# A change to a kernel

A Trainium2 kernel in Tile. Each change is traced through the code before it is run; then its result is given, and at the end why.

## The inputs

From the reference program:

~~~python
D_MODEL = 1024
BATCH = 1
SEQ = 512
DEPTH = 1
GRID_W = 64
CTX_LEN = 256
EPS = 1e-6
MLA_HEADS = 8
MLA_NOPE = 64
MLA_ROPE = 32
MLA_V_HEAD = 64
MLA_Q_LORA = 384
MLA_KV_LORA = 256
MLA_WIDTH = MLA_HEADS * MLA_V_HEAD
MLA_SCALE = (MLA_NOPE + MLA_ROPE) ** -0.5
ROPE_AXIS_DIM = MLA_ROPE // 2
ROPE_THETA = 10000.0
Q_BLOCK = 128
GLA_HEADS = 4
GLA_HEAD_K = 128
GLA_HEAD_V = 128
GLA_KEY = GLA_HEADS * GLA_HEAD_K
GLA_VALUE = GLA_HEADS * GLA_HEAD_V
GLA_QSCALE = GLA_HEAD_K ** -0.5
GATE_RANK = 16
GATE_NORM = 16.0
GLA_CHUNK = 64
D_FF = 2816
CONV_W = 3
IN_SPLITS = (MLA_Q_LORA, MLA_KV_LORA, MLA_ROPE, GLA_KEY, GLA_KEY, GLA_VALUE, GLA_VALUE, 2 * GATE_RANK, 2 * D_MODEL)
IN_COLS = sum(IN_SPLITS)
kernel_name = "hybrid_mla_gla_convglu_dit"
_drawn_inputs = setup_inputs
def setup_inputs(seed: int = 0) -> dict:
    key = jax.random.key(seed)
    ks = jax.random.split(key, 24)
    f32 = jnp.float32
    def normal(k, shape, s=1.0):
        return s * jax.random.normal(k, shape, f32)
    def dense(k, shape, fan_in, gain=1.0):
        return normal(k, shape, gain * fan_in ** -0.5)
    def norm_gain(k, shape):
        return 1.0 + normal(k, shape, 0.05)
    return {
        "x": normal(ks[0], (BATCH, SEQ, D_MODEL)),
        "c": normal(ks[1], (BATCH, D_MODEL)),
        "ctx": normal(ks[2], (BATCH, CTX_LEN, D_MODEL)),
        "c_ctx": normal(ks[3], (D_MODEL,)),
        "w_ada": dense(ks[4], (DEPTH, D_MODEL, 6 * D_MODEL), D_MODEL, 0.5),
        "b_ada": normal(ks[5], (DEPTH, 6 * D_MODEL), 0.01),
        "norm1_g": norm_gain(ks[6], (DEPTH, D_MODEL)),
        "w_in": dense(ks[7], (DEPTH, D_MODEL, IN_COLS), D_MODEL),
        "q_norm_g": norm_gain(ks[8], (DEPTH, MLA_Q_LORA)),
        "w_uq": dense(ks[9], (DEPTH, MLA_Q_LORA, MLA_HEADS * (MLA_NOPE + MLA_ROPE)), MLA_Q_LORA),
        "kv_norm_g": norm_gain(ks[10], (DEPTH, MLA_KV_LORA)),
        "w_ukv": dense(ks[11], (DEPTH, MLA_KV_LORA, MLA_HEADS * (MLA_NOPE + MLA_V_HEAD)), MLA_KV_LORA),
        "gla_w_decay": dense(ks[12], (DEPTH, 2, GATE_RANK, GLA_KEY), GATE_RANK),
        "gla_b_decay": normal(ks[13], (DEPTH, 2, GLA_KEY), 0.1),
        "gla_norm_g": norm_gain(ks[14], (DEPTH, GLA_HEAD_V)),
        "w_br_mla": dense(ks[15], (DEPTH, MLA_WIDTH, D_MODEL), MLA_WIDTH),
        "w_br_gla": dense(ks[16], (DEPTH, GLA_VALUE, D_MODEL), GLA_VALUE),
        "w_out": dense(ks[17], (DEPTH, D_MODEL, D_MODEL), D_MODEL),
        "norm2_g": norm_gain(ks[18], (DEPTH, D_MODEL)),
        "w_up": dense(ks[19], (DEPTH, D_MODEL, 2 * D_FF), D_MODEL),
        "conv_w": dense(ks[20], (DEPTH, CONV_W, CONV_W, D_FF), CONV_W * CONV_W),
        "conv_b": normal(ks[21], (DEPTH, D_FF), 0.01),
        "w_down": dense(ks[22], (DEPTH, D_FF, D_MODEL), D_FF),
        "final_g": norm_gain(ks[23], (D_MODEL,)),
    }
def setup_inputs(seed=0):
    import zlib
    import numpy as np
    out = dict(_drawn_inputs(seed))
    spreads = {}
    factors = {'ctx': 3.775,
     'c_ctx': 3.183,
     'b_ada': 5.415,
     'norm1_g': 4.866,
     'q_norm_g': 8.0,
     'w_uq': 4.111,
     'kv_norm_g': 8.0,
     'gla_w_decay': 3.211,
     'gla_b_decay': 8.0,
     'gla_norm_g': 8.0,
     'norm2_g': 3.533,
     'conv_b': 43.178}
    for name, (base, spread) in spreads.items():
        noise = np.random.default_rng([zlib.crc32(name.encode()), seed]).standard_normal(out[name].shape)
        drawn = base * np.exp(spread * noise) if base else spread * noise
        out[name] = jnp.asarray(drawn.astype(out[name].dtype))
    for name, factor in factors.items():
        out[name] = (out[name] * factor).astype(out[name].dtype)
    return out
~~~

## The kernel

This version passes the check below. Parts that the changes do not touch are left out, as marked.

~~~python
from contextlib import ExitStack
import numpy as np
import concourse.bass as bass
import concourse.tile as tile
from concourse import mybir
from concourse._compat import with_exitstack
F32 = mybir.dt.float32
F32R = mybir.dt.float32r
I32 = mybir.dt.int32
AF = mybir.ActivationFunctionType
ALU = mybir.AluOpType
AX = mybir.AxisListType
T = 512
C = 256
D = 1024
KT = 8
# ... lines 17 to 23 left out
ATT_SCALE = 96.0 ** -0.5
GQ_SCALE = 128.0 ** -0.5
CQ, CKV, CKR, CGQ, CGK, CGV, CGR, CLOW, CGA, CGB = (
    0, 384, 640, 672, 1184, 1696, 2208, 2720, 2752, 3776)
ROWS = [("c", 8), ("c_ctx", 8), ("norm1_g", 8), ("b_ada", 48), ("q_norm_g", 3), ("kv_norm_g", 2),
        ("gla_norm_g", 1), ("gla_b_decay", 8), ("norm2_g", 8), ("conv_b", 22)]
ROW0 = {}
_r = 0
for _n, _k in ROWS:
# ... lines 33 to 39 stand in the diff
    ident = np.eye(128, dtype=np.float32)
    twice_diag = np.ones((128, 128), np.float32) + ident
    below = ((i[:, None] % 64) < i[None, :64]).astype(np.float32)
    sel = np.zeros((128, 4), np.float32)
    for n in range(4):
        sel[n::32, n] = 1.0
    t = np.arange(T)
    inv = (np.float32(10000.0) ** (-np.arange(0, 16, 2, dtype=np.float32) / np.float32(16))).astype(np.float32)
    ar = (t // 64).astype(np.float32)[:, None] * inv
    ac = (t % 64).astype(np.float32)[:, None] * inv
    cos = np.concatenate([np.cos(ar), np.cos(ar), np.cos(ac), np.cos(ac)], 1).astype(np.float32)
    sin = np.concatenate([-np.sin(ar), np.sin(ar), -np.sin(ac), np.sin(ac)], 1).astype(np.float32)
    qt = np.zeros((128, T), np.float32)
    qt[0:64] = ATT_SCALE
    qt[64:96] = cos.T * np.float32(ATT_SCALE)
    qt[96:128] = -sin.T * np.float32(ATT_SCALE)
    kt = np.concatenate([cos.T, cos.T, -sin.T, sin.T], 0).astype(np.float32)
    return np.ascontiguousarray(
        np.concatenate([ident, sel, twice_diag, below, qt, kt], 1).astype(np.float32))
NCONST = 128 * 2 + 64 + 4
@with_exitstack
def block_kernel(ctx: ExitStack, tc: tile.TileContext, p, out):
    nc = tc.nc
    pinned, behind = set(), {}
    class Engine:
        def __init__(self, name, eng):
            self.name, self.eng = name, eng
        def __getattr__(self, op):
            fn = getattr(self.eng, op)
# ... lines 69 to 75 left out
    V, A, G, PE, SY = (Engine("V", nc.vector), Engine("A", nc.scalar), Engine("G", nc.gpsimd),
                       Engine("PE", nc.tensor), Engine("SY", nc.sync))
    cnt = [0]
    def tl(pool, shape, dt, tag, bufs=None):
        cnt[0] += 1
        kw = {} if bufs is None else {"bufs": bufs}
        return pool.tile(shape, dt, name=f"{tag}_{cnt[0]}", tag=tag, **kw)
    cpool = ctx.enter_context(tc.tile_pool(name="cpool", bufs=1))
    small = ctx.enter_context(tc.tile_pool(name="small", bufs=2))
    s4 = ctx.enter_context(tc.tile_pool(name="s4", bufs=30))
    st = ctx.enter_context(tc.tile_pool(name="st", bufs=4))
    psp = ctx.enter_context(tc.tile_pool(name="psp", bufs=4, space=bass.MemoryType.PSUM))
# ... lines 88 to 92 left out
    def S4(shape, dt=F32R):
        return tl(s4, shape, dt, "s4")
    def S4f():
        return S4([128, 1024], F32)
    def sm(n, tag, bufs=2):
        return tl(small, [128, n], F32, tag, bufs)
    def raw_tile():
        return tl(st, [128, 1024], F32, "raw", 3)
# ... lines 101 to 104 left out
    def tt(eng, out_, a, b, op):
        return eng.tensor_tensor(out=out_, in0=a, in1=b, op=op)
    def sub(eng, out_, a, b):
        return eng.tensor_tensor(out=out_, in0=a, in1=b, op=ALU.subtract)
    def split(hi, lo, src, eng=None):
        A.copy(hi, src)
        return sub(eng or G, lo, src, f(hi))
    def mm3(o, sh, sl, mh, ml, first, last):
        PE.matmul(o, lhsT=sh, rhs=mh, start=first, stop=False)
        PE.matmul(o, lhsT=sh, rhs=ml, start=False, stop=False)
        return PE.matmul(o, lhsT=sl, rhs=mh, start=False, stop=last)
    def mm(o, a, b, first=True, last=True):
        PE.matmul(o, lhsT=a, rhs=b, start=first, stop=last)
    def k3(t_, k, n):
        return t_[:, 0:k * n].rearrange("p (k n) -> p k n", k=k)
    def grp(ap, a):
        return ap.rearrange("p (a b) -> p a b", a=a)
# ... lines 122 to 125 left out
    def rstd(ss, n, inv_n):
        v, r, t = sm(n, f"rv{n}"), sm(n, f"rr{n}"), sm(n, f"rt{n}")
        V.tensor_scalar(out=v, in0=ss, scalar1=inv_n, scalar2=EPS, op0=ALU.mult, op1=ALU.add)
        V.tensor_scalar(out=r.bitcast(I32), in0=v.bitcast(I32), scalar1=-0.5, scalar2=1597463007.0,
                        op0=ALU.mult, op1=ALU.add)
        V.tensor_scalar(out=v, in0=v, scalar1=-0.5, scalar2=None, op0=ALU.mult)
        for _ in range(3):
# ... lines 133 to 140 left out
    def rstd_exp(ss, n, inv_n, v=None):
        r, t = sm(n, f"rr{n}"), sm(n, f"rt{n}")
        if v is None:
            v = sm(n, f"rv{n}")
            V.tensor_scalar(out=v, in0=ss, scalar1=-0.5 * inv_n, scalar2=-0.5 * EPS, op0=ALU.mult, op1=ALU.add)
        A.activation(r, v, AF.Ln, scale=-2.0)
        A.activation(r, r, AF.Exp, scale=-0.5)
        if n == 1:
            V.tensor_scalar(out=t, in0=r, scalar1=r, scalar2=v, op0=ALU.mult, op1=ALU.mult)
            V.tensor_scalar(out=r, in0=t, scalar1=1.5, scalar2=r, op0=ALU.add, op1=ALU.mult)
        else:
            tt(V, t, r, r, ALU.mult)
            tt(V, t, t, v, ALU.mult)
            V.scalar_tensor_tensor(out=r, in0=t, scalar=1.5, in1=r, op0=ALU.add, op1=ALU.mult)
# ... lines 155 to 161 stand in the diff
    def load_cols(w, c0, n=128, k0=0, k1=KT):
        r = raw_tile()
        load[0] = SY.dma_start(out=k3(r, k1 - k0, n), in_=w[:, k0:k1, c0:c0 + n])
        return r
    def split_w(r, n=1024, eng=None):
        h, l = whl()
        split(h[:, 0:n], l[:, 0:n], r[:, 0:n], eng)
        return h, l
    cst = tl(cpool, [128, NCONST], F32, "cst")
    pcol = tl(cpool, [128, 128], F32, "pcol")
    cwT = tl(cpool, [128, 198], F32, "cwT")
    ident = cst[:, 0:128]
    sel = cst[:, 128:132]
    twice_diag = cst[:, 132:260]
    below = cst[:, 260:324]
    ones = tl(cpool, [128, 1], F32, "ones")
    V.memset(ones, 1.0)
    one_r = tl(cpool, [128, 1], F32R, "one_r")
    V.memset(f(one_r), 1.0)
    csilu = tl(cpool, [128, KT], F32, "csilu")
    modsh2 = tl(cpool, [128, 8], F32, "modsh2")
    modsc2 = tl(cpool, [128, 8], F32, "modsc2")
    b1sc = tl(cpool, [128, 8], F32, "b1sc")
    b2sc = tl(cpool, [128, 8], F32, "b2sc")
    def cols(name, j, n):
# ... lines 187 to 196 stand in the diff
                    V.tensor_scalar(out=acc, in0=r3[:, k, :], scalar1=c_, scalar2=None, op0=ALU.mult)
                else:
# ... lines 199 to 207 stand in the diff
            if k == 0:
                V.tensor_scalar(out=acc, in0=r_[0][:, 0, :], scalar1=c_, scalar2=None, op0=ALU.mult)
            else:
                V.scalar_tensor_tensor(out=acc, in0=r_[k // 4][:, k % 4, :], scalar=c_, in1=acc, op0=ALU.mult,
                                       op1=ALU.add)
    def mod_small(acc, dst, add_cols, mul_cols):
        ps = pb()
        for i in range(2):
            mm(ps[:, i:i + 1], acc[:, i * 128:(i + 1) * 128], ones[:, 0:1])
        tt(V, dst, ps[:, 0:2], add_cols, ALU.add)
        if mul_cols is not None:
            tt(V, dst, dst, mul_cols, ALU.mult)
    def mod_fin(j, acc):
        j2 = 2 * (j % 4)
        if j < 4:
            mod_small(acc, modsh2[:, j2:j2 + 2], cols("b_ada", 24 + j2, 2), None)
        else:
            mod_small(acc, modsc2[:, j2:j2 + 2], b2sc[:, j2:j2 + 2], cols("norm2_g", j2, 2))
    def mp_tile():
        return sm(256, "mp", 2)
    def total(ps, hi, lo):
        for x in (hi, lo):
            mm(ps, one_r.broadcast_to([128, 128]), x, x is hi, x is lo)
    def mod_bcast(acc, dst):
        ps = pb()
        mm(ps[:, 0:256], ones.broadcast_to([128, 128]), acc)
        tt(V, dst, dst, ps[:, 0:256], ALU.add)
    begun, ended = [], [0]
    def mod_begin(tile_, acc=None):
        begun.append(mod_part(3072 + len(begun) * 256, mp_tile() if acc is None else acc, tile_))
# ... lines 238 to 241 left out
    hTh = [S4([128, 2, 512]) for _ in range(4)]
    hTl = [S4([128, 2, 512]) for _ in range(4)]
    cTh, cTl = [], []
    def lat(kt, a=0, n=512):
        return hTh[kt // 2][:, kt % 2, a:a + n], hTl[kt // 2][:, kt % 2, a:a + n]
    def cxt(kt, a=0, n=256):
        return cTh[kt // 4][:, kt % 4, a:a + n], cTl[kt // 4][:, kt % 4, a:a + n]
    def tok(kt, t):
        return lat(kt, t * 128, 128) if t < 4 else cxt(kt, (t - 4) * 128, 128)
    def proj(w, ps, tokens=lat, n=512):
        wh, wl = k3(w[0], 8, 128), k3(w[1], 8, 128)
        for k in range(KT):
# ... lines 254 to 256 left out
    LF = S4([128, 1024])
    lfs = LF[:, 0:768]
    wst = S4([128, 1024])
    oT = [None] * 4
    masks = S4f()
    cstat2, filler = masks[:, 0:512], masks[:, 512:1024]
    cstat = [grp(cstat2[:, 256 * i:256 * i + 256], KT) for i in range(2)]
    with tc.tile_pool(name="e1", bufs=1) as e1:
        def EK(n=768, dt=F32):
            return tl(e1, [128, n], dt, "kT", 4)
# ... lines 267 to 296 stand in the diff
            SY.dma_start(out=xs[t], in_=src)
        def load_wq(k):
            wq_raw.append(EK())
            SY.dma_start(out=wq_raw[k], in_=w_uq[:, k, :])
        def load_wkv(k):
            wkv_raw.append(raw_tile())
            SY.dma_start(out=wkv_raw[k], in_=w_ukv[:, k, :])
        kvw = [[S4([128, 4, 256]) for _ in range(2)] for _ in range(2)]
        wpair = []
        def split_latents(j, parts=(0, 1)):
            r = wraw[j]
# ... lines 308 to 311 left out
            for i in parts:
                (h_, l_), w = both[i]
                if len(parts) == 1 and i == 1:
                    V.tensor_copy(h_, w)
                    sub(G, l_, w, f(h_))
# ... lines 317 to 319 left out
        def split_wq(k):
            r3 = grp(wq_raw[k], 8)
            h_, l_ = whl()
            h3, l3 = grp(h_, 8), grp(l_, 8)
            for (a, b, c) in ((0, 96, 0), (96, 128, 64)):
                A.copy(h3[:, :, a:b], r3[:, :, c:c + b - a])
                sub(V, l3[:, :, a:b], r3[:, :, c:c + b - a], f(h3[:, :, a:b]))
# ... lines 327 to 329 left out
        def split_wkv(s, k):
            if k == 0:
                wkv[s] = (S4([128, 1024]), S4([128, 1024])) if s else whl()
            r4 = wkv_raw[k].rearrange("p (h s d) -> p h s d", h=8, s=2)[:, :, s, :]
            hv, lv = [grp(w[:, k * 512:(k + 1) * 512], 8) for w in wkv[s]]
            A.copy(hv, r4)
            sub(G, lv, r4, f(hv))
        def load_misc():
            src = k3(raw_tile(), 8, 128)
            SY.dma_start(out=src[:, :, 0:32], in_=w_in[:, :, CKR:CKR + 32])
            for x in range(2):
                SY.dma_start(out=src[:, :, 64 + 32 * x:80 + 32 * x], in_=w_in[:, :, CLOW + 16 * x:CLOW + 16 * x + 16])
            return src
        def split_misc(src):
            mh, ml_ = S4([128, 8, 128]), S4([128, 8, 128])
            sw_i = src[:, :, 0:32].rearrange("p k (a s d) -> p k a s d", a=2, s=2)
            sw_o = src[:, :, 32:64].rearrange("p k (a s d) -> p k a s d", a=2, s=2)
            lo_o = src[:, :, 64:128].rearrange("p k (x u d) -> p k x u d", x=2, u=2)
# ... lines 348 to 350 left out
            split(mh, ml_, src, V)
            return mh, ml_
        mr = []
        def misc_copy():
            mr.append(S4f())
            for d in range(2):
                A.copy(mr[0][64 * d:64 * d + 32, 0:512], mps[0][64 + 32 * d:96 + 32 * d, :])
        def misc_parts():
            for d in range(2):
                rw = slice(64 * d, 64 * d + 32)
                G.tensor_copy(lfs[rw, 0:512], mr[0][rw, 0:512])
                sub(G, lfs[64 * d + 32:64 * d + 64, 0:512], mr[0][rw, 0:512], f(lfs[rw, 0:512]))
        def decay_weights():
            r, wd2 = S4f(), S4([128, 2, 512])
            for d in range(2):
                SY.dma_start(out=r[64 * d:64 * d + 16, 0:512], in_=p["gla_w_decay"][0, d])
            for d in range(2):
                yield
                rw = slice(64 * d, 64 * d + 16)
                G.tensor_copy(wd2[rw, 0, :], r[rw, 0:512])
                yield
                sub(G, wd2[rw, 1, :], r[rw, 0:512], f(wd2[rw, 0, :]))
                for n in range(3):
                    SY.dma_start(out=f(wst)[64 * d + 16 * n:64 * d + 16 * n + 16, 512 * d:512 * d + 512],
                                 in_=f(wd2)[rw, n % 2, :])
        junk = tl(e1, [128, 1024], mybir.dt.bfloat16, "ph", 2)
        def squared(t0):
            ss = sm(2, "ssx2")
            for t in range(2):
                A.activation(junk, xs[t0 + t], AF.Square, accum_out=ss[:, t:t + 1])
            return ss
        def normalised(t, a, b):
            V.tensor_scalar(out=xs[t][:, a:b], in0=xs[t][:, a:b], scalar1=rx[t // 2][:, t % 2:t % 2 + 1], scalar2=None,
                            op0=ALU.mult)
        rx = [None, None, None]
        shc, scc = tl(small, [128, 8, 2], F32, "shc", 1), tl(small, [128, 8, 2], F32, "scc", 1)
        two, single = [p2(), p2()], [pb() for _ in range(4)]
        accK, accQ, accR, mp = *two, single[0], single[3]
        kb_ = [accK[:, 0:512], accK[:, 512:1024]]
# ... lines 390 to 397 stand in the diff
                        mm(mp[32 * g:32 * g + 32, 0:128], cstat[i][:, kt, :], ada[j][i][:, kt, :], (i, rnd) == (0, 0),
                           (i, rnd) == (1, 1))
# ... lines 400 to 407 stand in the diff
        tps = [0]
        def columns(j, ctx_, t0, n):
            tps[0] += not ctx_
            tp = (mp if j < 6 else single[2])[:, j % 2 * 256:j % 2 * 256 + 256] if ctx_ else single[1 + tps[0] % 2]
            for t in range(n):
                PE.transpose(tp[:, t * 128:(t + 1) * 128], xs[4 * ctx_ + t0 + t][:, j * 128:(j + 1) * 128], ident)
# ... lines 414 to 421 stand in the diff
        def kv_w(j, k):
            return [kvw[j // 4][i][:, j % 4, k * 128:(k + 1) * 128] for i in range(2)]
        def kv_latents(j, a, b):
            h_, l_ = lat(j, a, b - a)
            for k in range(2):
                mm3(kb_[k][:, a:b], *kv_w(j, k), h_, l_, j == 0 and a == 0, j == 7)
        def q_latents(j, a, b, k0=0, k1=3):
            h_, l_ = lat(j, a, b - a)
            for k in range(k0, k1):
                ws = slice(k * 128, (k + 1) * 128)
                mm3(qb_[k][:, a:b], wj[j][0][:, ws], wj[j][1][:, ws], h_, l_, j == 0 and a == 0, j == 7)
        def fill(ps, n, width=256):
# ... lines 434 to 457 stand in the diff
        V.reciprocal(sc_, se)
        tt(V, csilu, cc[:, 0:8], sc_[:, 0:8], ALU.mult)
# ... lines 460 to 485 stand in the diff
            normalised(t, 0, 256)
        for t in (1, 2):
            normalised(t, 256, 1024)
        tp = columns(0, 0, 2, 2)
        modulated(0, 0, 2, 2, tp)
        rows = modulation(1)
        tp = columns(1, 0, 0, 4)
        kv_latents(0, 256, 512)
        factors(1, rows)
        normalised(3, 256, 1024)
        split_latents(1)
        modulated(1, 0, 0, 4, tp)
        q_latents(0, 256, 512)
        load_ada(2)
        load_w(2)
        load_ada(3)
# ... lines 502 to 511 stand in the diff
                load_ada(5)
                load_w(5)
                load_x(4)
                load_x(5)
                SY.dma_start(out=cst[:, 132:NCONST], in_=p["consts"][:, 132:NCONST])
            elif j == 3:
                load_ada(6)
                load_w(6)
                load_ada(7)
                load_w(7)
            elif j == 4:
                for k in range(2):
                    load_wq(k)
                SY.dma_start(out=qtab, in_=p["consts"][:, NCONST:NCONST + 512])
                SY.dma_start(out=kcos[0:64, :], in_=p["consts"][0:64, NCONST + 512:NCONST + 1024])
                SY.dma_start(out=ksin[0:64, :], in_=p["consts"][64:128, NCONST + 512:NCONST + 1024])
# ... lines 528 to 531 left out
        def context(a, b):
            tp = [columns(kt, 1, 0, 2) for kt in range(a, b)]
            for kt in range(a, b):
                modulated(kt, 1, 0, 2, tp[kt - a])
        mraw_, ssc = [], sm(2, "ssx2")
        for j in range(1, 8):
            n = j + 1
            if n < 8:
                tp = columns(n, 0, 0, 4)
                rows = modulation(n)
            if j in (5, 6):
                for t in (4, 5):
# ... lines 544 to 557 stand in the diff
                factors(n, rows)
                q_latents(j, 0, 512, 0, 2)
                modulated(n, 0, 0, 4, tp)
                if j >= 5:
                    context(2 * j - 10, 2 * j - 8)
                q_latents(j, 0, 512, 2, 3)
            extra_loads(j)
            if j in (3, 4):
                A.activation(junk, xs[j + 1], AF.Square, accum_out=ssc[:, j - 3:j - 2])
            if j == 3:
                for _ in range(2):
                    cTh.append(S4([128, 4, 256]))
                    cTl.append(S4([128, 4, 256]))
            elif j == 4:
                rx[2] = rstd_exp(ssc, 2, 1.0 / D)
            elif j == 6:
                split_wq(0)
        pinned.discard("SY")
        def spread(ps, r_, n):
            for t in range(n):
                mm(ps[:, t * 128:(t + 1) * 128], r_[:, t:t + 1].broadcast_to([128, 128]), ident)
        def totals(ss, sq, n):
            for t in range(n):
                for i, s_ in enumerate(sq):
                    mm(ss[:, t:t + 1], s_[:, t * 128:(t + 1) * 128], ones[:, 0:1], i == 0, i == len(sq) - 1)
        def scaled(v, ss, width):
            V.tensor_scalar(out=v, in0=ss, scalar1=-0.5 / width, scalar2=-0.5 * EPS, op0=ALU.mult, op1=ALU.add)
        kvLh, kvLl, kvC = S4([128, 2, 512]), S4([128, 2, 512]), S4([128, 4, 256])
        def kvl(k, t=None):
            if t is None:
# ... lines 588 to 593 left out
        def misc(i, k0=0, k1=KT):
            tokens, n = ((lat, 512), (cxt, 256))[i]
            for k in range(k0, k1):
                h_, l_ = tokens(k)
                mm3(mps[i], mwh[:, k, :], mwl[:, k, :], h_, l_, k == 0, k == 7)
        def misc_out(i):
            n = (512, 256)[i]
            for d in range(2):
                src = mps[i][64 + 32 * d:96 + 32 * d, :]
                hi = lfs[64 * d:64 * d + 32, 512 * i:512 * i + n]
                A.copy(hi, src)
                sub(V, lfs[64 * d + 32:64 * d + 64, 512 * i:512 * i + n], src, f(hi))
        VV = [S4([128, 1024]) for _ in range(6)]
# ... lines 607 to 613 left out
        def q_table(qp):
            X = tl(e1, [128, 512], F32, "X", 1)
            tt(V, X, qp, qtab, ALU.mult)
            return X
        def q_parts(h, X):
            q2 = S4([128, 2, 512])
            A.copy(q2[:, 0, :], X)
            sub(G if h else V, q2[:, 1, :], X, f(q2[:, 0, :]))
# ... lines 622 to 649 left out
        def scores(h, n):
# ... lines 651 to 655 left out
            mx, rs = sm(1, "mx", 4), sm(1, "rs", 4)
            V.tensor_reduce(out=mx, in_=sp[:, 0:768], op=ALU.max, axis=AX.X, negate=True)
            pt = EP() if n < 2 else raw_tile()[:, 0:768]
            P[h].append(pt)
            open_.append((pt, rs, sp, mx))
        def exped():
            for pt, rs, sp, mx in open_:
                A.activation(pt, sp[:, 0:768], AF.Exp, bias=mx, accum_out=rs)
            exped_.extend(open_)
            open_.clear()
        def normed(n=4):
            for pt, rs, sp, mx in exped_[:n]:
                V.reciprocal(rs, rs)
                G.tensor_scalar(out=pt, in0=pt, scalar1=rs, scalar2=1.0, op0=ALU.mult, op1=ALU.mult)
            del exped_[:n]
        def heads_out(h, po):
            i, pr = h % 2, h // 2
            if i == 0:
                oT[pr] = S4([128, 2, 512])
# ... lines 675 to 679 left out
        def turned(h, s):
            half, kk = divmod(s, 3)
            tp = single[s % 2]
            for m in range(2):
                for n in range(2):
                    PE.transpose(tp[:, m * 256 + n * 128:m * 256 + (n + 1) * 128],
                                 P[h][2 * half + n][:, (2 * kk + m) * 128:(2 * kk + m + 1) * 128], ident)
# ... lines 687 to 690 left out
        def weighed(h, s, po, x2_):
            half, kk = divmod(s, 3)
            vs = slice(h * 128, (h + 1) * 128)
            for m in range(2):
                kt = 2 * kk + m
# ... lines 696 to 709 left out
        def gla_v(t, k0=0, k1=KT):
# ... lines 711 to 774 left out
        vq = sm(6, "rv6")
        def q_latent(k):
            g_ = col("q_norm_g", k)
            A.activation(qch[k], qb_[k], AF.Copy, scale=g_)
# ... lines 779 to 784 left out
        sk, sq = [EK() for _ in range(2)], []
        for k in range(2):
            A.activation(sk[k][:, 0:512], kb_[k], AF.Square)
# ... lines 788 to 792 left out
        sq.append(EK())
        A.activation(sq[0][:, 0:512], qb_[0], AF.Square)
# ... lines 795 to 798 left out
        for k in (1, 2):
            sq.append(EK())
            A.activation(sq[k][:, 0:512], qb_[k], AF.Square)
# ... lines 802 to 805 left out
        for k in range(2):
            V.scalar_tensor_tensor(out=kn[k][:, 0:512], in0=kb_[k], scalar=col("kv_norm_g", k), in1=rb[:, 0:512],
                                   op0=ALU.mult, op1=ALU.mult)
            if k == 0:
                sc = EK()
                A.activation(sc[:, 0:512], single[1], AF.Square)
# ... lines 812 to 825 left out
        spread(single[0], rq[:, 0:4], 4)
# ... lines 827 to 835 left out
        for k in range(2):
            V.scalar_tensor_tensor(out=kc[:, 256 * k:256 * k + 256], in0=cb_[k], scalar=col("kv_norm_g", k),
                                   in1=rb[:, 0:256], op0=ALU.mult, op1=ALU.mult)
        A.copy(kvC[:, 0:2, :], kc[:, 0:512].rearrange("p (k n) -> p k n", k=2))
        tt(V, qtab, qtab, single[0], ALU.mult)
# ... lines 841 to 846 left out
        kTh, kTl = [EK(768, F32R), EK(768, F32R)], [EK(768, F32R), EK(768, F32R)]
        A.copy(kTh[0][64:128, :], rot[0:64, :])
        sub(V, kTl[0][64:128, :], rot[0:64, :], f(kTh[0][64:128, :]))
        values(0, single[0])
        key_parts(0)
        q_mm(1, single[1])
        misc_out(1)
        key_parts(1)
        values_out(0, single[0])
        misc_copy()
        X1 = q_table(single[1])
        scores(0, 0)
        q_parts(1, X1)
        values(1, single[3])
        scores(0, 1)
        values(2, single[1])
# ... lines 863 to 866 left out
        values_out(1, single[3])
        scores(0, 2)
        normed()
        values_out(2, single[1])
# ... lines 871 to 873 left out
        values(3, single[2])
        step = turned(0, 0)
        exped()
        values_out(3, single[2])
        normed()
        pinned.discard("G")
        pend = None
        for h in range(NH):
            po = single[2 + h % 2]
# ... lines 883 to 891 left out
    def sigmoid(dst, ps):
        A.activation(dst, ps, AF.Exp, scale=-1.0)
        A.activation(dst, dst, AF.Ln, bias=1.0)
        return A.activation(dst, dst, AF.Exp, scale=-1.0)
    yT = [None] * GH
    m1 = [None] * 4
    gt1 = S4([128, 1024], F32)
    G.dma_start(out=gt1, in_=p["b_ada"][0:1, 2048:3072].broadcast_to([128, 1024]))
    gate_ = ctx.enter_context(tc.tile_pool(name="gate", bufs=1))
    gt2 = tl(gate_, [128, 1024], F32, "gt2")
    G.memset(gt2, 0.0)
    SY.dma_start(out=gt2[0:1, :], in_=p["b_ada"][0:1, 5120:6144])
# ... lines 904 to 911 stand in the diff
    with tc.tile_pool(name="egl", bufs=1) as eg:
        smask = LF[:, 768:1024].bitcast(mybir.dt.bfloat16)
        pinned.add("G")
        G.memset(smask, 1.0)
        G.memset(grp(smask, 4)[:, :, 0:1], 0.0)
        pinned.discard("G")
        one_c = ones[:, 0:1].broadcast_to([128, 256])
        def E2(tag, n, bufs):
# ... lines 920 to 923 left out
        def proj_kq(h):
            wk = split_w(load_cols(w_in, CGK + h * 128))
# ... lines 926 to 930 left out
            wq = split_w(load_cols(w_in, CGQ + h * 128))
# ... lines 932 to 934 left out
            A.activation(gq, qp, AF.Copy, scale=GQ_SCALE)
            return gk, gq
        def decay(h):
            zp, zc = p2(), [pb(), pb()]
            T1, T2, C1, C2 = E2("T1", 512, 2), E2("T2", 512, 2), E2("C1", 256, 1), E2("C2", 256, 1)
            for d in range(2):
                wd = wst[:, d * 512 + h * 128:d * 512 + (h + 1) * 128]
                mm(zp[:, d * 512:(d + 1) * 512], wd, lfs[:, 0:512])
                mm(zc[d][:, 0:256], wd, lfs[:, 512:768])
            z2 = (zp[:, 0:512], zp[:, 512:1024])
            c2 = (zc[0][:, 0:256], zc[1][:, 0:256])
            for t1, t2, z in ((T1, T2, z2), (C1, C2, c2)):
                for d in range(2):
                    bd = col("gla_b_decay", 4 * d + h)
                    A.activation(t1[:, d, :], z[d], AF.Abs, bias=bd)
                    V.tensor_scalar(out=t2[:, d, :], in0=z[d], scalar1=bd, scalar2=0.0, op0=ALU.add, op1=ALU.min)
                A.activation(t1, t1, AF.Exp, scale=-1.0)
                A.activation(t1, t1, AF.Ln, bias=1.0)
# ... lines 953 to 958 left out
            for d, (mi, la, tot) in enumerate(((63, 127, 255), (64, 0, 0))):
                B4 = grp(T1[:, d, :], 4)
                V.tensor_copy(ml[:, 0, 4 * d:4 * d + 4], B4[:, :, mi])
                V.tensor_copy(ml[:, 1, 4 * d:4 * d + 4], B4[:, :, la])
                sub(V, grp(T2[:, d, :], 4), B4, B4[:, :, mi:mi + 1].broadcast_to([128, 4, 128]))
# ... lines 964 to 966 left out
            A.activation(ml, ml, AF.Exp, scale=1.0 / 16)
            A.activation(T1, T2, AF.Exp, scale=1.0 / 16)
            A.activation(T2, T2, AF.Exp, scale=-1.0 / 16)
            A.activation(C1, C2, AF.Exp, scale=1.0 / 16)
# ... lines 971 to 973 left out
        def apply(kq, dec):
            gk, gq = kq
            T1, T2, C1, C2, ml = dec
            Qp, Qi = S4([128, 2, 512], F32), S4([128, 2, 512], F32)
            tt(G, C1, rep(gk[:, 512:768], 2), C1, ALU.mult)
# ... lines 979 to 985 left out
        def to_tokens(dec, Q):
            T1, T2, C1, C2, ml = dec
            Qp, Qi = Q
            tp, tc_ = p2(), pb()
            for d in range(2):
                for t in range(2):
                    PE.transpose(tc_[:, d * 256 + t * 128:d * 256 + (t + 1) * 128], C1[:, d, t * 128:(t + 1) * 128], ident)
            V.tensor_copy(C2, grp(tc_, 2))
            for d in range(2):
                for t in ORDER[d][:3]:
                    PE.transpose(tp[:, d * 512 + t * 128:d * 512 + (t + 1) * 128], Qi[:, d, t * 128:(t + 1) * 128], ident)
            A.copy(T1[:, 0, 0:384], tp[:, 0:384])
            A.copy(T1[:, 1, 128:512], tp[:, 640:1024])
            tt(V, g8(Qi), g8(Qp), each(ml[:, 0, :], 128), ALU.mult)
        def states(h, dec):
# ... lines 1001 to 1003 left out
            for d in range(2):
                for t in range(2):
                    mm(up[:, d * 512:d * 512 + 128], C2[:, d, t * 128:(t + 1) * 128], vh(h, 4 + t), t == 0, t == 1)
                for n in range(3):
                    t = ORDER[d][n]
                    mm(up[:, d * 512 + (n + 1) * 128:d * 512 + (n + 2) * 128], T1[:, d, t * 128:(t + 1) * 128], vh(h, t))
# ... lines 1010 to 1018 left out
        def output(h, dec, Q, St):
            K = dec[1]
            Qp, Qi = Q
            xy = grp(p2(), 4)
            lo_, hi_ = slice(0, 64), slice(64, 128)
            for t in range(4):
                xt = xy[:, t, :]
                c0, c1 = slice(t * 128, t * 128 + 64), slice(t * 128 + 64, t * 128 + 128)
                cs = slice(t * 128, t * 128 + 128)
                mm(grp(xt[hi_, :], 2)[:, :, lo_], K[:, 1, c1], Qp[:, 1, cs])
                mm(xt[lo_, 64:192], K[:, 0, c0], Qp[:, 0, cs])
                mm(xt[hi_, 64:128], K[:, 0, c1], Qp[:, 0, c1])
                mm(xt[lo_, 0:64], K[:, 1, c0], Qp[:, 1, c0])
# ... lines 1032 to 1035 left out
            for hf in range(2):
                rw = slice(64 * hf, 64 * hf + 64)
                V.copy_predicated(grp(Am, 4)[rw, :, rw], below.bitcast(I32).rearrange("p (a b) -> p a b", a=1)[rw]
# ... lines 1039 to 1060 left out
        def gate_out(h, on, gr):
            tp = pb()
# ... lines 1063 to 1065 left out
            V.scalar_tensor_tensor(out=gr, in0=tp, scalar=col("gla_norm_g", 0), in1=gr, op0=ALU.mult, op1=ALU.mult)
# ... lines 1067 to 1133 left out
        SY.dma_start(out=x2[t], in_=p["x"][0, t * 128:(t + 1) * 128, :])
    mg = [None] * 8
    wo = []
    def load_wo(k, tile_=raw_tile):
        r = tile_()
        load[0] = SY.dma_start(out=r, in_=w_out[:, k, :])
# ... lines 1140 to 1150 left out
    with tc.tile_pool(name="emg", bufs=1) as em_:
# ... lines 1152 to 1205 left out
        def w_out_norm(t):
            cs = slice(t * 128, (t + 1) * 128)
            mp = p2()
# ... lines 1209 to 1223 left out
        def transposed(t, xn):
            cs = slice(t * 128, (t + 1) * 128)
            for kk in range(2):
                tp = pb()
                for k in range(4):
                    PE.transpose(tp[:, k * 128:(k + 1) * 128], xn[:, (4 * kk + k) * 128:(4 * kk + k + 1) * 128], ident)
                ht = tl(em_, [128, 4, 128], F32, "ht2", 2)
                for k in range(4):
                    kt = 4 * kk + k
                    if t == 2 and kt == 2:
                        behind["V"] = over[0]
                    src = tp[:, k * 128:(k + 1) * 128]
                    if t == 3 and kk == 1:
                        A.activation(ht[:, k, :], src, AF.Identity, scale=modsc2[:, kt:kt + 1],
                                     bias=modsh2[:, kt:kt + 1])
# ... lines 1239 to 1262 left out
    with tc.tile_pool(name="eff", bufs=1) as ef:
        def up_out(i, ps):
# ... lines 1265 to 1272 left out
            for dy in (-1, 0, 1):
                for dx in (-1, 0, 1):
                    if dy == 0 and dx == 0:
                        continue
                    r0, r1 = max(0, -dy), 8 - max(0, dy)
                    c0, c1 = max(0, -dx), 64 - max(0, dx)
# ... lines 1279 to 1367 left out
        for n in range(NP):
# ... lines 1369 to 1371 left out
            wa = split_w(r, eng=G if n < 2 else V)
            r = raw_()
            SY.dma_start(out=r, in_=sums_[n][:, 0:1024])
            wb = whl()
            low = split(*wb, r, G if n < 2 else V)
            a, z = n == 0, n == NP - 1
            product(p1, first[n], 0, wa, 0, a, z)
            product(p6, first[n], 768, wa, 512, a, z)
            product(p7, first[n], 512, wb, 512, a, z)
            product(p5, first[n], 256, wb, 0, a, z)
            if n == 0:
                for k in range(NF - NL, NF):
                    last.append(S4f())
                    load[0] = SY.dma_start(out=last[-1], in_=w_down[:, k, :])
            elif n in (3, 4, 6, 7):
                r = last[len(wl_)]
                with tc.issue_after(low.ins):
                    tt(V, r, r, gt2, ALU.mult)
                    wl_.append((S4([128, 1024]), S4([128, 1024])))
# ... lines 1391 to 1393 left out
        u1, u2, u7, c22 = halves(S4f()), halves(S4f()), halves(S4f()), halves(S4f())
# ... lines 1395 to 1404 left out
        def back(n, which, w):
            z = n == NP - 1
            for x in which:
                if x == 2:
                    product(p2_, w[2], 0, w[0], 0, n == 0, z)
                elif x == 4:
# ... lines 1411 to 1413 left out
        x2 = [S4f() for _ in range(4)]
        for n in range(NP):
            if n:
                bw.append(back_weights(n))
            if n == NP - 4:
                with tc.issue_after(load[0].ins):
                    for t in (2, 3, 0, 1):
                        SY.dma_start(out=x2[t], in_=x2_[t])
                    SY.dma_start(out=fg, in_=p["final_g"].rearrange("(a b) -> a b", a=1).broadcast_to([128, 1024]))
# ... lines 1423 to 1427 left out
        def gated(t, half, src, plus):
            hs = slice(512 * half, 512 * half + 512)
            if src is not None:
                tt(V, plus, src, plus, ALU.add)
# ... lines 1432 to 1450 left out
        for t in range(4):
            last = t == 3
            o_t = S4f()
            parts = [(0, 512), (512, 768), (768, 1024)] if last else [(0, 512), (512, 1024)]
            ss = sm(len(parts), f"ssf{len(parts)}")
# ... lines 1456 to 1459 left out
            for i, (a, b) in enumerate(parts):
                if not last:
                    residual(t, a, b, acc[t][i])
                elif i == 0:
# ... lines 1464 to 1466 left out
                elif i == 1:
# ... lines 1468 to 1477 left out
                if last and i == 2:
                    V.scalar_tensor_tensor(out=o_t[:, a:b], in0=x2[t][:, a:b], scalar=1.0, in1=x2[t][:, a:b], op0=ALU.mult,
                                           op1=ALU.mult, accum_out=ss[:, i:i + 1])
                else:
                    A.activation(o_t[:, a:b], x2[t][:, a:b], AF.Square, accum_out=ss[:, i:i + 1])
                if not last or i == 0:
                    tt(G, x2[t][:, a:b], x2[t][:, a:b], fg[:, a:b], ALU.mult)
            s1 = sm(1, "ssg")
            tt(V, s1, ss[:, 0:1], ss[:, 1:2], ALU.add)
            if last:
                V.tensor_scalar(out=s1, in0=s1, scalar1=-0.5 / D, scalar2=-0.5 * EPS, op0=ALU.mult, op1=ALU.add)
                v = sm(1, "rv1")
                V.scalar_tensor_tensor(out=v, in0=ss[:, 2:3], scalar=-0.5 / D, in1=s1, op0=ALU.mult, op1=ALU.add)
# ... lines 1491 to 1493 left out
            for i in range(2):
                hs = slice(512 * i, 512 * i + 512)
                if last and i == 1:
                    V.scalar_tensor_tensor(out=x2[t][:, hs], in0=x2[t][:, hs], scalar=r2, in1=fg[:, hs], op0=ALU.mult,
                                           op1=ALU.mult)
                elif t == 2 and i == 0:
                    V.tensor_scalar(out=x2[t][:, hs], in0=x2[t][:, hs], scalar1=r2, scalar2=None, op0=ALU.mult)
                else:
# ... lines 1502 to 1517 stand in the diff
    with tile.TileContext(nc, **TC_KW) as tc:
        block_kernel(tc, args, out)
    r = run_bass_kernel_spmd(nc, [arrays], core_ids=[0])
    return r.results[0]["out_0_dram"]
~~~

## The check

Each version is built for the chip and then run in the instruction-level simulator with its race detector on. The run must end, and the outputs must be finite and agree with the reference within bounds. A version can fail by a data race, a semaphore race, a deadlock, NaN or inf, wrong values, a read of memory that it has not written, or a refusal by the build. The simulator fills memory that was never written with NaN and refuses most reads of bytes that still belong to an earlier tile. Tile gives a tile its slot at its first write; tiles of one tag take their slots in the order in which the code first writes them, while other ready work may be reordered; a deadlock over slots is found when the kernel is built.

## Change 1, to the kernel above

~~~diff
--- before.py
+++ after.py
@@ -33,7 +33,6 @@
     ROW0[_n] = _r
     _r += _k
 NROWS = _r
-NROW1 = ROW0["q_norm_g"]
 def _constants():
     k = {}
     i = np.arange(128)
@@ -155,7 +154,7 @@
         return r
     def view(name):
         return p[name][0].rearrange("(k p) n -> p k n", p=128)
-    w_in, w_ada, w_uq, w_ukv = view("w_in"), view("w_ada"), view("w_uq"), view("w_ukv")
+    w_in, w_uq, w_ukv = view("w_in"), view("w_uq"), view("w_ukv")
     w_brm, w_brg, w_out, w_up, w_down = (view("w_br_mla"), view("w_br_gla"), view("w_out"), view("w_up"),
                                          view("w_down"))
     load = [None]
@@ -187,10 +186,13 @@
         return pcol[:, ROW0[name] + j:ROW0[name] + j + n]
     def col(name, j):
         return cols(name, j, 1)
+    def ada_half(c0, i):
+        return p["ada_rest"][(c0 - 2048) // 256, i]
     def mod_part(c0, acc, tile_):
         for k0 in (0, 4):
-            r3 = k3(tile_(), 4, 256)
-            SY.dma_start(out=r3, in_=w_ada[:, k0:k0 + 4, c0:c0 + 256])
+            r = tile_()
+            SY.dma_start(out=r, in_=ada_half(c0, k0 // 4))
+            r3 = k3(r, 4, 256)
             for k in range(4):
                 c_ = csilu[:, k0 + k:k0 + k + 1]
                 if k0 + k == 0:
@@ -199,9 +201,10 @@
                     V.scalar_tensor_tensor(out=acc, in0=r3[:, k, :], scalar=c_, in1=acc, op0=ALU.mult, op1=ALU.add)
         return acc
     def mod_steps(c0, acc, tile_):
-        r_ = [k3(tile_(), 4, 256) for _ in range(2)]
+        r_ = [tile_() for _ in range(2)]
         for i in range(2):
-            load[0] = SY.dma_start(out=r_[i], in_=w_ada[:, 4 * i:4 * i + 4, c0:c0 + 256])
+            load[0] = SY.dma_start(out=r_[i], in_=ada_half(c0, i))
+        r_ = [k3(r, 4, 256) for r in r_]
         for k in range(KT):
             yield
             c_ = csilu[:, k:k + 1]
@@ -267,30 +270,20 @@
         def EP():
             return tl(e1, [128, 768], F32, "P", 4)
         qtab = tl(e1, [128, 512], F32, "qtab")
-        X0 = tl(e1, [128, 512], F32, "X", 1)
-        pk, pk2, pw = X0[:, 0:128], X0[:, 128:256], grp(X0[:, 256:512], 2)
         kcos, ksin = tl(e1, [128, 512], F32, "pl", 2), tl(e1, [128, 512], F32, "pl", 2)
         V.memset(cstat2, 0.0)
         V.memset(filler, 1.0)
         G.memset(f(wst), 0.0)
-        def load_rows(eng, name, k):
-            src = p[name]
-            if name == "c_ctx":
-                src = src.rearrange("(a b) -> a b", b=128)
-            elif name == "gla_b_decay":
-                src = src[0].rearrange("x (a b) -> (x a) b", b=128)
-            else:
-                src = src.rearrange("x (a b) -> (x a) b", b=128)
-            r0 = ROW0[name]
-            eng.dma_start(out=pk[r0:r0 + k, :] if r0 < NROW1 else pk2[r0 - NROW1:r0 - NROW1 + k, :], in_=src)
         ada, wraw, wj, xs, wq_raw, wkv_raw = {}, {}, {}, {}, [], []
         def load_ada(j):
-            ada[j] = S4([128, 8, 128], F32), k3(raw_tile(), 8, 128)
+            r = S4f(), raw_tile()
             for i in range(2):
-                SY.dma_start(out=ada[j][i], in_=w_ada[:, :, i * 1024 + j * 128:i * 1024 + j * 128 + 128])
-        def load_w(j):
-            wraw[j] = EK()
-            SY.dma_start(out=wraw[j][:, 0:640], in_=w_in[:, j, CQ:CQ + 640])
+                SY.dma_start(out=r[i], in_=p["ada_first"][j, i])
+            ada[j] = [k3(x, 8, 128) for x in r]
+        def load_w(j, a=0, b=640):
+            if a == 0 or j not in wraw:
+                wraw[j] = EK()
+            SY.dma_start(out=wraw[j][:, a:b], in_=w_in[:, j, CQ + a:CQ + b])
         def load_x(t):
             xs[t] = S4([128, 1024], F32)
             src = p["x"][0, t * 128:(t + 1) * 128, :] if t < 4 else p["ctx"][0, (t - 4) * 128:(t - 3) * 128, :]
@@ -390,8 +383,6 @@
         qb_ = [accQ[:, 0:512], accQ[:, 512:1024], accR]
         def modulation(j):
             for i in range(2):
-                if j == 0 and i == 1:
-                    fill(accK, 1, 128)
                 for rnd in range(2):
                     for g in range(4):
                         kt = 2 * g + rnd
@@ -400,8 +391,12 @@
             rows = EP()[:, 0:128]
             V.tensor_copy(rows, mp[:, 0:128])
             return rows
+        def first_modulation(i):
+            for kt in range(KT):
+                mm(mp[:, 2 * i:2 * i + 2], ada[0][i][:, kt, :], cstat[0][:, kt, 0:2], kt == 0, kt == 7)
         def factors(j, rows):
-            mm(mp[:, 0:4], rows, sel)
+            if rows is not None:
+                mm(mp[:, 0:4], rows, sel)
             V.tensor_scalar(out=shc[:, j, :], in0=mp[:, 0:2], scalar1=col("b_ada", j), scalar2=None, op0=ALU.add)
             V.tensor_scalar(out=scc[:, j, :], in0=mp[:, 2:4], scalar1=b1sc[:, j:j + 1], scalar2=col("norm1_g", j),
                             op0=ALU.add, op1=ALU.mult)
@@ -414,8 +409,12 @@
             return tp
         def modulated(j, ctx_, t0, n, tp):
             ht = EP()
-            A.activation(ht[:, 0:128 * n], tp[:, 0:128 * n], AF.Identity, scale=scc[:, j, ctx_:ctx_ + 1],
-                         bias=shc[:, j, ctx_:ctx_ + 1])
+            if (j, ctx_, t0) == (0, 0, 0):
+                V.tensor_scalar(out=ht[:, 0:128 * n], in0=tp[:, 0:128 * n], scalar1=scc[:, 0, 0:1],
+                                scalar2=shc[:, 0, 0:1], op0=ALU.mult, op1=ALU.add)
+            else:
+                A.activation(ht[:, 0:128 * n], tp[:, 0:128 * n], AF.Identity, scale=scc[:, j, ctx_:ctx_ + 1],
+                             bias=shc[:, j, ctx_:ctx_ + 1])
             h_, l_ = cxt(j) if ctx_ else lat(j, t0 * 128, n * 128)
             V.tensor_copy(h_, ht[:, 0:128 * n])
             sub(V, l_, ht[:, 0:128 * n], f(h_))
@@ -434,24 +433,19 @@
             for _ in range(n):
                 mm(ps[:, 0:width], filler[:, 0:128], filler[:, 0:width])
         pinned |= {"PE", "V", "A", "G", "SY"}
-        for name, k in ROWS[0:4]:
-            load_rows(A, name, k)
-        SY.dma_start(out=cst[:, 0:132], in_=p["consts"][:, 0:132])
+        A.dma_start(out=pcol[:, 0:NROWS], in_=p["cols"][:, 0:NROWS])
         load_x(0)
+        A.dma_start(out=cst[:, 0:132], in_=p["consts"][:, 0:132])
         load_x(1)
         load_ada(0)
-        load_w(0)
         load_x(2)
+        load_w(0, 384, 640)
         load_x(3)
+        load_w(0, 0, 384)
         load_ada(1)
         load_w(1)
-        fill(accK, 3)
-        fill(accK, 1, 128)
-        ps_ = single[1]
-        PE.transpose(ps_[:, 0:16], pk[0:16, :], ident[0:16, 0:16])
-        fill(accK, 2)
+        fill(accK, 8)
         cc = pcol[:, 0:16]
-        V.tensor_copy(cc, ps_[:, 0:16])
         se, sc_ = sm(16, "se", 1), sm(16, "sc_", 1)
         A.activation(se, cc, AF.Exp, scale=-1.0)
         V.tensor_scalar(out=se, in0=se, scalar1=1.0, scalar2=None, op0=ALU.add)
@@ -460,26 +454,27 @@
         V.tensor_copy(cstat[0][:, :, 0], csilu)
         tt(V, cstat[0][:, :, 1], cc[:, 8:16], sc_[:, 8:16], ALU.mult)
         G.tensor_copy(cstat[1][:, :, 2:4], cstat[0][:, :, 0:2])
-        ss = squared(0)
-        PE.transpose(single[2][:, 0:NROW1], pk[0:NROW1, :], ident[0:NROW1, 0:NROW1])
-        fill(accK, 1)
-        V.tensor_copy(pcol[:, 16:NROW1], single[2][:, 16:NROW1])
         for dst, j in ((b1sc, 8), (b2sc, 32)):
             V.tensor_scalar(out=dst, in0=pcol[:, ROW0["b_ada"] + j:ROW0["b_ada"] + j + 8], scalar1=1.0, scalar2=None,
                             op0=ALU.add)
+        ss = squared(0)
+        first_modulation(0)
+        fill(accK, 1, 128)
         rx[0] = rstd_exp(ss, 2, 1.0 / D)
         for t in range(2):
             normalised(t, 0, 256)
-        rows = modulation(0)
+        first_modulation(1)
         tp = columns(0, 0, 0, 2)
-        factors(0, rows)
-        fill(accK, 4, 128)
+        factors(0, None)
+        fill(accK, 5)
+        ss = sm(2, "ssx2")
+        A.activation(junk, xs[2], AF.Square, accum_out=ss[:, 0:1])
+        modulated(0, 0, 0, 2, tp)
         split_latents(0, [0])
-        modulated(0, 0, 0, 2, tp)
         split_latents(0, [1])
+        A.activation(junk, xs[3], AF.Square, accum_out=ss[:, 1:2])
         kv_latents(0, 0, 256)
         q_latents(0, 0, 256)
-        ss = squared(2)
         normalised(0, 256, 1024)
         rx[1] = rstd_exp(ss, 2, 1.0 / D)
         for t in (2, 3):
@@ -502,10 +497,7 @@
         load_w(3)
         def extra_loads(j):
             if j == 1:
-                for name, k in ROWS[4:]:
-                    load_rows(G, name, k)
-                for (dst, a, b) in ((pw[:, 0, :], 0, 128), (pw[0:70, 1, :], 128, 198)):
-                    G.dma_start(out=dst, in_=p["conv_w"][0].rearrange("a b (c d) -> (a b c) d", d=128)[a:b])
+                G.dma_start(out=cwT, in_=p["cols"][:, NROWS:NROWS + 198])
                 load_ada(4)
                 load_w(4)
             elif j == 2:
@@ -544,14 +536,6 @@
                     normalised(t, 512 * (j - 5), 512 * (j - 4))
             elif j == 7:
                 context(4, 8)
-            if j == 5:
-                ps_ = single[2 - tps[0] % 2]
-                n2 = NROWS - NROW1
-                PE.transpose(ps_[:, 0:n2], pk2[0:n2, :], ident[0:n2, 0:n2])
-                PE.transpose(ps_[:, 128:256], pw[:, 0, :], ident)
-                PE.transpose(ps_[:, 256:326], pw[0:70, 1, :], ident[0:70, 0:70])
-                V.tensor_copy(pcol[:, NROW1:NROWS], ps_[:, 0:n2])
-                V.tensor_copy(cwT, ps_[:, 128:326])
             kv_latents(j, 0, 512)
             if n < 8:
                 split_latents(n)
@@ -904,8 +888,9 @@
     def gate_part(j, pool):
         acc = gt2[:, j * 256:j * 256 + 256]
         for k0 in (0, 4):
-            r3 = k3(tl(pool, [128, 1024], F32, "wa", 2), 4, 256)
-            SY.dma_start(out=r3, in_=w_ada[:, k0:k0 + 4, 5120 + j * 256:5376 + j * 256])
+            r = tl(pool, [128, 1024], F32, "wa", 2)
+            SY.dma_start(out=r, in_=ada_half(5120 + j * 256, k0 // 4))
+            r3 = k3(r, 4, 256)
             for k in range(4):
                 V.scalar_tensor_tensor(out=acc, in0=r3[:, k, :], scalar=csilu[:, k0 + k:k0 + k + 1], in1=acc,
                                        op0=ALU.mult, op1=ALU.add)
@@ -1502,16 +1487,23 @@
                     A.activation(x2[t][:, hs], x2[t][:, hs], AF.Copy, scale=r2)
                 (A if last and i == 0 else SY).dma_start(out=out[0, t * 128:(t + 1) * 128, hs], in_=x2[t][:, hs])
 TC_KW = {"schedule_with_timeline_sim": True}
-_INS = ["x", "c", "ctx", "c_ctx", "w_ada", "b_ada", "norm1_g", "w_in", "q_norm_g", "w_uq", "kv_norm_g", "w_ukv",
-        "gla_w_decay", "gla_b_decay", "gla_norm_g", "w_br_mla", "w_br_gla", "w_out", "norm2_g", "w_up", "conv_w",
-        "conv_b", "w_down", "final_g"]
+_INS = ["x", "ctx", "b_ada", "w_in", "w_uq", "w_ukv", "gla_w_decay", "w_br_mla", "w_br_gla", "w_out", "w_up", "w_down",
+        "final_g"]
+def _laid_out(inputs):
+    a = {n: np.asarray(inputs[n]) for n in _INS}
+    w = np.asarray(inputs["w_ada"])[0]
+    a["ada_first"] = w[:, 0:2048].reshape(8, 128, 2, 8, 128).transpose(3, 2, 1, 0, 4).reshape(8, 2, 128, 1024)
+    a["ada_rest"] = w[:, 2048:].reshape(2, 4, 128, 16, 256).transpose(3, 0, 2, 1, 4).reshape(16, 2, 128, 1024)
+    rows = [np.asarray(inputs[n]).reshape(-1, 128) for n, _ in ROWS] + [np.asarray(inputs["conv_w"]).reshape(-1, 128)]
+    a["cols"] = np.concatenate(rows, 0).T
+    a["consts"] = _constants()
+    return {n: np.ascontiguousarray(x) for n, x in a.items()}
 def kernel(**inputs):
     import concourse.bacc as bacc
     from concourse.bass_utils import run_bass_kernel_spmd
     nc = bacc.Bacc("TRN2", target_bir_lowering=False, num_devices=1, dynamic_dma_scratch_size=4096)
     arrays, args = {}, {}
-    for name in _INS + ["consts"]:
-        a = _constants() if name == "consts" else np.ascontiguousarray(inputs[name])
+    for name, a in _laid_out(inputs).items():
         arrays[f"in_{name}_dram"] = a
         args[name] = nc.dram_tensor(f"in_{name}_dram", a.shape, mybir.dt.from_np(a.dtype), kind="ExternalInput").ap()
     out = nc.dram_tensor("out_0_dram", (1, T, D), F32, kind="ExternalOutput").ap()
~~~

### Trace

1. The diff in order.
 - `NROW1` and `w_ada` go; the `view("w_ada")` name leaves the list.
 - `ada_half` reads `p["ada_rest"][(c0 - 2048) // 256, i]`; `mod_part`, `mod_steps` and `gate_part` load flat [128, 1024] tiles from it.
 - `X0`, `pk`, `pk2`, `pw` and `load_rows` go: tag "X" of e1 loses its early tile.
 - `load_ada` uses `S4f()` plus `raw_tile()` and `p["ada_first"][j, i]`.
 - `load_w(j, a=0, b=640)` loads column parts of a "kT" tile (4 slots).
 - `modulation` loses its fill; `first_modulation` is new, on `mp` = `single[3]`, columns 0:4; `factors` skips the `sel` matmul when rows is None.
 - `modulated` gets a Vector branch for (0, 0, 0).
 - The prologue: `pcol` by one DMA, loads reordered, transposes gone, fills and squares moved.
 - `extra_loads(1)` loads `cwT` by DMA; the transposes at j == 5 go.
 - The host builds `ada_first`, `ada_rest`, `cols` and `consts`.

2. Does `ada_first` hold the old bytes? `w[:, 0:2048].reshape(8, 128, 2, 8, 128)` has axes (k, p, i, j, c). `transpose(3, 2, 1, 0, 4)` makes (j, i, p, k, c), then (8, 2, 128, 1024). The old source was column `i * 1024 + j * 128 + c` of row k*128+p, viewed as p, k, c. For j=0, i=0; j=3, i=1; and j=7, i=1 the column starts are 0, 1408 and 1920, and they agree. `ada[j] = [k3(x, 8, 128) for x in r]` gives the same view.

3. Does `ada_rest` agree? The reshape axes are (half, k, p, n, c), 2·4·128 = 1024 rows and 16·256 = 4096 columns. After the transpose the order is (n, half, p, k, c). The parts in `begun` start at 3072, index 4, and the eighth, 4864, has index 11. `gate_part` at 5120 has index 12 and j=3 at 5888 index 15, the last. `k0 // 4` is 0 or 1. The layouts and bounds close.

4. Do the columns agree? ROWS adds to 8+8+8+48+3+2+1+8+8+22 = 116 = NROWS. `conv_w` has 9·2816/128 = 198 rows, so `cols` is [128, 314]. `pcol[:, 0:NROWS]` fits its 128 columns; `cwT` takes 116:314, exactly 198. Row-major reshaping gives the same rows as the removed `load_rows` and `(a b c) d` view, and `.T` replaces the transposes. `pcol` is written by `A.dma_start(out=pcol[:, 0:NROWS], ...)` before its first read, `A.activation(se, cc, ...)`, in the same traced code, so Tile records that dependency. `cwT` likewise precedes the convolution. Both are plain copies between DRAM and SBUF, legal for the queues used.

5. Does `first_modulation` produce what `factors` reads? `mm(mp[:, 2 * i:2 * i + 2], ada[0][i][:, kt, :], cstat[0][:, kt, 0:2], kt == 0, kt == 7)` yields 128 channels by 2 columns. For i=0 the columns are 0:2, for i=1 they are 2:4. Column 0 of `cstat[0]` is `csilu`, column 1 the context. `factors` takes `mp[:, 0:2]` for the shift and `mp[:, 2:4]` for the scale, the same four values that `sel` once summed. Does the start flag at i=1 harm the first group? The Trainium skill's PSUM page says that `first_mm` clears bits over the bank and not data; the group for i=0 has ended with its eighth matmul, so its columns 0:2 stay. Both groups sit in order on TensorE. Sound.

6. Is the new Vector branch legal? `in0=tp` is the only PSUM tensor input; `scc[:, 0, 0:1]` and `shc[:, 0, 0:1]` are F32 [128, 1] pointer scalars of one dtype, and `ht` is in SBUF. Multiply then add equals the Identity with scale and bias. `factors(0, None)` writes both scalars beforehand. This closes.

7. The loads of weight 0. The calls in order are:
 `load_w(0, 384, 640)` and, after `load_x(3)`, `load_w(0, 0, 384)`.
 First call: a=384, `j not in wraw` is true because `wraw` starts as `{}`. `wraw[0] = EK()` makes tile W1, and columns 384:640 of W1 are written from w_in columns 384:640.
 Second call: the test is `if a == 0 or j not in wraw:`. Key 0 is present, but a == 0 is true. `wraw[0] = EK()` therefore makes a second tile, W2, and rebinds the name. The DMA writes `wraw[j][:, a:b]`, columns 0:384 of W2 only.

8. Who writes W2[:, 384:640]? `load_w(1)`, `load_w(2)` and the later calls use a=0, b=640 and other keys. `load_wq` makes further `EK()` tiles of its own. No printed line writes `wraw[0]` again. The answer is nobody; the 256 columns for the KV latents lie in W1, which no name reaches any more.

9. Does anything read them? `split_latents(0, [0])` and `split_latents(0, [1])` begin with `r = wraw[j]`, now W2. The lines that build `both` are left out. The printed lines still fix the need: CQ = 0 and CKV = 384, the passing code loads one tile of 640 columns, and the loop splits two pairs. `kv_w(0, k)` reads `kvw[0][i][:, 0, k*128:(k+1)*128]`, whose 256 columns have to come from source columns 384:640; `wj[0]` takes 0:384. The two parts together cover both ranges, so one of the two calls reads W2[:, 384:640].

10. What stands in those bytes? Tag "kT" has 4 slots and e1 has just opened, with W1 as the first tile. If W2 takes a fresh slot, its columns 384:640 were never written. If W2 takes W1's slot after W1's release, those bytes still belong to an earlier tile. Neither is a valid read, whatever the scheduling. Only j=0 is hit: for j=1, a=0 and b=640 write the full range.

11. Could the extra tile deadlock the four slots first? W1 has one access, its DMA, and no reader, so its release waits on nothing later. W2 and `load_w(1)` then take two others, and `load_w(2)` comes after the `split_latents(0, ...)` calls in the code. No cycle follows from these lines.

12. The remaining places. "X" is first made in `q_table` with the same shape [128, 512]. `ssx2` has 2 slots and still three tiles by `ssc`; the first is consumed by `rstd_exp` for `rx[0]`. `fill(accK, 8)` and `fill(accK, 5)` precede `kv_latents(0, 0, 256)`, whose first matmul has start set. `columns(0, 0, 0, 2)` uses `single[2]`, free of the removed transpose. No second fault appears.

13. Weighing. The one fault is certain on every schedule: `split_latents` for j=0 reads columns 384:640 of a tile whose only write was 0:384. NaN in `kvw` and then in `kb_` would be its consequence in fresh memory, but the unwritten read comes first. The forecast is a failure by a read of memory that was never written or still belongs to W1, with NaN as the next likeliest label.

Verdict before the run: it reads memory that it has not written, or goes out of bounds (chance of passing: 3 in 100).

### Result

The version read memory that it had not written, or went out of bounds.

~~~text
RuntimeError: Attempt to read data for sbuf tensor kT_45_132 (id: 44) accessed memory that's uninitialized
~~~

## Trying a fix

Steps 7 to 10 found this fault. The message's tensor kT_45_132 is a tile of tag "kT", the tag that EK() gives; it fits the second tile bound to wraw[0], whose columns 384:640 no DMA writes. A repair has to make the tile once per key, so that both column loads land in it.

~~~diff
--- before.py
+++ after.py
@@ -282,5 +282,5 @@
             ada[j] = [k3(x, 8, 128) for x in r]
         def load_w(j, a=0, b=640):
-            if a == 0 or j not in wraw:
+            if j not in wraw:
                 wraw[j] = EK()
             SY.dma_start(out=wraw[j][:, a:b], in_=w_in[:, j, CQ + a:CQ + b])
~~~

With the test on the key alone, load_w(0, 384, 640) makes the tile and load_w(0, 0, 384) fills its other columns, so 0:640 is written before split_latents(0, ...). Every other key is loaded once with the defaults and still gets its own tile. The tag "kT" has one tile fewer, as before the change, which adds no slot pressure. What remains is a second fault, in the layouts or the PSUM groups, that the first one hid; the trace's checks make that unlikely. Chance of passing: 90 in 100.

The patched version passed the check.

The run confirms that, with `if j not in wraw:`, the build succeeds and the outputs agree with the reference in the simulator; the patched version was not run on a chip. The patch cures the fault: both column loads now write the tile that `split_latents` reads. It adds no wait of its own and gives up no part of the change, since the load in two parts stays. The printed lines show no other place to mend.

## Why change 1 failed

The deciding rule comes from the check: a version can fail by a read of memory that it has not written. Before the change each call of `load_w` made one tile and filled its columns 0:640 with one DMA, so an unconditional `EK()` did no harm. Once a key is loaded in two calls, the tile has to be made by the first of them only.

By the code a chip would be harmed too: the KV latent weights of block 0 never reach the tile that is split, so leftover bytes would be used in their place (not run).

The trace in hindsight. Steps 7 and 8 decided it, and both hold: the rebinding of `wraw[0]`, and the finding that "No printed line writes `wraw[0]` again". Recounted: 640 - 384 = 256 unwritten columns, and three tiles of tag "ssx2". Step 9 inferred the read range from the widths and from `kv_w`, since the lines that build `both` are left out. Step 10 left open whether the slot was fresh or reused; the word "uninitialized" fits the fresh slot, likely. The failing run stopped at this read, so it did not check the values of steps 2 to 6. The patched version keeps those lines and agrees with the reference in the simulator.

To carry over. When one load is split into column parts behind a helper that allocates on demand, run the helper for each call in order and check that every column a read takes has been written, in the tile which that read uses, before the read.
